# A change to a kernel

A Trainium2 kernel in Tile. Each change is traced through the code before it is run; then its result is given, and at the end why.

## The inputs

From the reference program:

~~~python
D_MODEL = 1024
BATCH = 1
SEQ = 2048
DEPTH = 1
CHUNK = 64
Q_BLOCK = 128
N_MEM = 256
EPS = 1e-6
FOX_HEADS = 8
FOX_HEAD_DIM = 64
FOX_WIDTH = FOX_HEADS * FOX_HEAD_DIM
GDN_HEADS = 4
GDN_HEAD_DIM = 128
GDN_WIDTH = GDN_HEADS * GDN_HEAD_DIM
CONV_K = 4
MEM_HEADS = 4
MEM_HEAD_DIM = 128
MEM_WIDTH = MEM_HEADS * MEM_HEAD_DIM
N_BRANCH = 3
BRANCH_WIDTH = 512
IN_SIZES = (FOX_WIDTH, FOX_WIDTH, FOX_WIDTH, FOX_HEADS, FOX_WIDTH,
            GDN_WIDTH, GDN_WIDTH, GDN_WIDTH, GDN_HEADS, GDN_HEADS, GDN_WIDTH,
            MEM_WIDTH, MEM_WIDTH,
            N_BRANCH * D_MODEL)
N_IN = sum(IN_SIZES)
kernel_name = 'hybrid_fox_gdn_memory_gated_merge'
_drawn_inputs = setup_inputs
def setup_inputs(seed: int = 0) -> dict:
    key = jax.random.key(seed)
    ks = jax.random.split(key, 16)
    f32 = jnp.float32
    x = jax.random.normal(ks[0], (BATCH, SEQ, D_MODEL), f32)
    mem = jax.random.normal(ks[1], (BATCH, N_MEM, D_MODEL), f32)
    norm_g = 1.0 + 0.02 * jax.random.normal(ks[2], (DEPTH, D_MODEL), f32)
    w_in = jax.random.normal(ks[3], (DEPTH, D_MODEL, N_IN), f32) * (D_MODEL ** -0.5)
    b_fg = 1.0 + 3.0 * jax.random.uniform(ks[4], (DEPTH, FOX_HEADS), f32)
    b_merge = 0.02 * jax.random.normal(ks[5], (DEPTH, N_BRANCH * D_MODEL), f32)
    conv_w = jax.random.normal(ks[6], (DEPTH, CONV_K, 3 * GDN_WIDTH), f32) * (CONV_K ** -0.5)
    a_log = jnp.log(jax.random.uniform(ks[7], (DEPTH, GDN_HEADS), f32, 1.0, 16.0))
    dt0 = jnp.exp(jax.random.uniform(ks[8], (DEPTH, GDN_HEADS), f32,
                                     float(np.log(1e-3)), float(np.log(1e-1))))
    dt_bias = dt0 + jnp.log(-jnp.expm1(-dt0))
    gdn_norm_g = 1.0 + 0.02 * jax.random.normal(ks[9], (DEPTH, GDN_HEAD_DIM), f32)
    mem_norm_g = 1.0 + 0.02 * jax.random.normal(ks[10], (DEPTH, D_MODEL), f32)
    w_mem_kv = jax.random.normal(ks[11], (DEPTH, D_MODEL, 2 * MEM_WIDTH), f32) * (D_MODEL ** -0.5)
    w_branch = jax.random.normal(ks[12], (DEPTH, N_BRANCH, BRANCH_WIDTH, D_MODEL), f32) * (BRANCH_WIDTH ** -0.5)
    w_out = jax.random.normal(ks[13], (DEPTH, D_MODEL, D_MODEL), f32) * (0.5 * D_MODEL ** -0.5)
    final_norm_g = 1.0 + 0.02 * jax.random.normal(ks[14], (D_MODEL,), f32)
    return {'x': x, 'mem': mem, 'norm_g': norm_g, 'w_in': w_in, 'b_fg': b_fg,
            'b_merge': b_merge, 'conv_w': conv_w, 'a_log': a_log, 'dt_bias': dt_bias,
            'gdn_norm_g': gdn_norm_g, 'mem_norm_g': mem_norm_g, 'w_mem_kv': w_mem_kv,
            'w_branch': w_branch, 'w_out': w_out, 'final_norm_g': final_norm_g}
def setup_inputs(seed=0):
    import zlib
    import numpy as np
    out = dict(_drawn_inputs(seed))
    spreads = {}
    factors = {'mem': 3.612,
     'norm_g': 8.0,
     'b_merge': 21.69,
     'gdn_norm_g': 64.0,
     'mem_norm_g': 8.0,
     'w_mem_kv': 3.419,
     'final_norm_g': 8.257}
    for name, (base, spread) in spreads.items():
        noise = np.random.default_rng([zlib.crc32(name.encode()), seed]).standard_normal(out[name].shape)
        drawn = base * np.exp(spread * noise) if base else spread * noise
        out[name] = __import__('jax').numpy.asarray(drawn.astype(out[name].dtype))
    for name, factor in factors.items():
        out[name] = (out[name] * factor).astype(out[name].dtype)
    return out
~~~

## The kernel

This version passes the check below. Parts that the changes do not touch are left out, as marked.

~~~python
import collections
import heapq
from contextlib import ExitStack
import concourse.bass as bass
import concourse.tile as tile
from concourse import mybir
from concourse.masks import make_identity
from concourse._compat import with_exitstack
F32 = mybir.dt.float32
F32R = mybir.dt.float32r
BF16 = mybir.dt.bfloat16
AF = mybir.ActivationFunctionType
ALU = mybir.AluOpType
AX = mybir.AxisListType
PSUM = bass.MemoryType.PSUM
DRAM = bass.MemoryType.DRAM
P = 128
EPS = 1e-6
INF = float("inf")
class Plan:
    LAT = 0.35
# ... lines 22 to 30 left out
    def at(self, t, fn):
        self.n += 1
        heapq.heappush(self.events, (t, self.n, fn))
    def op(self, eng, dur, after=0.0):
        start = max(self.t[eng], after)
        self.t[eng] = start + dur
        return start + dur + self.LAT
    def act(self, n, after=0.0):
        return self.op("act", 0.2 + 0.00083 * n, after)
    def dve(self, n, after=0.0):
        return self.op("dve", 0.08 + 0.00104 * n, after)
    def pool(self, n, after=0.0):
        return self.op("pool", 0.1 + 0.0022 * n, after)
    def dma(self, kb=0.0, after=0.0):
# ... lines 45 to 48 left out
    def add(self, gen):
        part = [gen, None]
        try:
            part[1] = next(gen)
        except StopIteration:
            return
        self.parts.append(part)
    def run(self, last):
        last = [last, next(last)]
        def when(part):
            w = part[1][0]
            return w() if callable(w) else w
        while self.parts or last or self.events:
# ... lines 62 to 75 left out
            except StopIteration:
                if part is last:
                    last = None
                else:
                    self.parts.remove(part)
class Feed:
    def __init__(self, pl, n):
        self.pl, self.left, self.asked = pl, n, collections.deque()
    def ask(self, load, use):
        self.asked.append((load, use))
        self.pump()
    def pump(self):
        while self.asked and self.left:
            load, use = self.asked.popleft()
            self.left -= 1
            tile, t = load()
            self.pl.at(t, lambda: self.landed(use, tile))
    def landed(self, use, tile):
        use(tile)
        self.left += 1
        self.pump()
class Stores:
    def __init__(self, pl):
        self.pl, self.q = pl, collections.deque()
    def ask(self, t, fn, tile=True):
        self.q.append((fn, tile))
        self.pl.at(t, lambda: self.go(fn))
    def go(self, fn):
        while any(f is fn for f, _ in self.q):
            self.q.popleft()[0]()
    def leave(self, n):
        while sum(tile for _, tile in self.q) > n:
            self.q.popleft()[0]()
class Ring:
    def __init__(self, pool, tag, n):
        self.pool, self.tag, self.free, self.i = pool, tag, [0.0] * n, 0
    def when(self):
        return self.free[self.i % len(self.free)]
    def take(self, name):
        k = self.i % len(self.free)
        self.i += 1
        self.free[k] = INF
        t = self.pool.tile([P, 512], F32, tag=self.tag, name=name, bufs=len(self.free))
        return t, k
    def done(self, k, t):
        self.free[k] = t
def later(*ws):
    return lambda: max(w() if callable(w) else w for w in ws)
# ... lines 124 to 126 left out
def tile_trunk(ctx, tc, x, mem, norm_g, w_in, w_lg, b_fg, b_mg, conv_w, a_log, dt_b,
               gdn_g, mem_g, w_kv, w_br, w_out, final_g, out):
    nc = tc.nc
    S, D = x.shape
    NM = mem.shape[0]
    KT = D // P
    NG = S // 512
    NCH = S // P
    CPS = min(8, NCH)
    NSET = NCH // CPS
    pl = Plan()
    const = ctx.enter_context(tc.tile_pool(name="const", bufs=1))
    dram = ctx.enter_context(tc.tile_pool(name="dram", bufs=1, space=DRAM))
# ... lines 140 to 143 left out
    ident = const.tile([P, P], F32, name="ident")
# ... lines 145 to 152 left out
    def move(dst, src, kb=0.0, after=0.0):
        nc.sync.dma_start(dst, src)
        return pl.dma(kb, after)
    def load_consts():
        move(gn_col, gdn_g)
        move(bmg, b_mg)
        nc.vector.tensor_scalar(bmg, bmg, 0.5, None, ALU.mult)
        move(cw, conv_w)
    Gt = const.tile([P, NCH, 4], F32, name="Gt")
    Bt = const.tile([P, NCH, 4], F32, name="Bt")
    WQ = const.tile([P, NCH, 4], F32, name="WQ")
    EGL = const.tile([P, NCH, 4], F32, name="EGL")
    dq = [dram.tile([P, 4, 512], F32, name=f"dq{g}") for g in range(NG)]
    dk = [dram.tile([P, 4, 512], F32, name=f"dk{g}") for g in range(NG)]
    dv = [dram.tile([P, 4, 512], F32, name=f"dv{g}") for g in range(NG)]
    dza = [dram.tile([P, 4, 512], F32, name=f"dza{g}") for g in range(NG)]
    dzb = [dram.tile([P, 4, 512], F32, name=f"dzb{g}") for g in range(NG)]
    dzm = [dram.tile([P, 4, 512], F32, name=f"dzm{g}") for g in range(NG)]
    dgq = [dram.tile([P, 4, 12, P], F32, name=f"dgq{g}") for g in range(NG)]
    dgt = [dram.tile([P, 24, 512], F32, name=f"dgt{g}") for g in range(NG)]
    dya = [dram.tile([P, 4, 512], F32, name=f"dya{g}") for g in range(NG)]
    dyb = [dram.tile([P, 4, 512], F32, name=f"dyb{g}") for g in range(NG)]
    dym = [dram.tile([P, 4, 512], F32, name=f"dym{g}") for g in range(NG)]
    dpt = [[dram.tile([P, 8, 512], F32, name=f"dpt{n}_{g}") for g in range(NG)] for n in range(3)]
    dF = dram.tile([2, 8, S], F32, name="dF")
    dG = [dram.tile([4, 512], F32, name=f"dG{g}") for g in range(NG)]
    dkq = [dram.tile([P, 8, P], F32, name=f"dkq{c}") for c in range(NCH)]
    dau = [dram.tile([P, 4, 2, P], F32, name=f"dau{c}") for c in range(NCH)]
# ... lines 181 to 187 stand in the diff
        r = pool.tile([P, n], F32, tag=tag + "r", name=tag + "r")
        nc.vector.reciprocal(r, s)
        t = pool.tile([P, n], F32, tag=tag + "t", name=tag + "t")
        nc.vector.tensor_mul(t, r, r)
        nc.vector.tensor_mul(t, t, src)
        nc.vector.tensor_scalar(t, t, -0.5, 1.5, ALU.mult, ALU.add)
        nc.vector.tensor_mul(dst, r, t)
        return pl.op("dve", 0.4, pl.op("act", 1.5, after))
    HA = list(range((NG + 1) // 2))
    HB = list(range((NG + 1) // 2, NG))
    sA, sB, sW = ExitStack(), ExitStack(), ExitStack()
    wp = sW.enter_context(tc.tile_pool(name="wp", bufs=2, side="right"))
    hpB = sB.enter_context(tc.tile_pool(name="hpB", bufs=1, side="right"))
    hpA = sA.enter_context(tc.tile_pool(name="hpA", bufs=1, side="right"))
    hh = [(hpA if g in HA else hpB).tile([P, KT, 512], F32R, name=f"hh{g}") for g in range(NG)]
    hl = [(hpA if g in HA else hpB).tile([P, KT, 512], F32R, name=f"hl{g}") for g in range(NG)]
    ps1 = ExitStack()
    psw = ps1.enter_context(tc.tile_pool(name="psw", bufs=3, space=PSUM))
    rg, rc = Ring(psw, "g", 3), Ring(psw, "c", 3)
    hready = [INF] * NG
    hhalf = [INF] * 2
    state = {"gates_a": False, "fox": False, "pv": 0}
    done = {}
    def load_x(pool, src, row, bufs):
        xt = pool.tile([P, D], F32, tag="xt", name="xt", bufs=bufs)
        return xt, move(xt, src[row: row + P, :], 512)
    def rms_transposed(pool, load, ntile, g_bc, hi, lo, col0, ring, batch, on_dve=(), parts=1):
        tend = 0.0
        for t0 in range(0, ntile, batch):
# ... lines 217 to 219 left out
            for t in range(t0, t0 + batch):
                xt, td = load(t)
                acc = ss[:, t - t0:t - t0 + 1]
# ... lines 223 to 237 left out
            rs = pool.tile([P, batch], F32, tag="rs", name="rs")
            t1 = rsqrt(pool, rs, ss, batch, "p0", t1)
            for t in range(t0, t0 + batch):
                xt = xts[t - t0]
                nc.vector.scalar_tensor_tensor(xt, xt, rs[:, t - t0:t - t0 + 1], g_bc, ALU.mult, ALU.mult)
                t2 = pl.dve(D, t1)
                for hf in range(KT // 4):
                    yield later(t2, ring.when), 0.44
                    pt, kb = ring.take("ptx")
                    pt = four(pt)
# ... lines 248 to 250 left out
                    sl = (slice(None), slice(hf * 4, hf * 4 + 4), slice(col0 + t * P, col0 + (t + 1) * P))
# ... lines 252 to 257 left out
    def load_w(src, nm, eng_lo=None):
        kt = src.shape[1]
        cell = []
        def load():
            raw = wp.tile([P, kt, P], F32, tag="wraw", name=f"wr_{nm}")
            return raw, move(raw, src, kt * 64)
        def use(raw):
# ... lines 265 to 288 left out
    def ev_copy(dst, i, eng="dve"):
        def f(g, ps):
            t = ev_tile("evc")
            if eng == "dve":
                nc.vector.tensor_copy(t, ps)
                e = pl.dve(512, pl.pe)
            else:
                nc.scalar.copy(t, ps)
                e = pl.act(512, pl.pe)
            outs.ask(e, lambda: move(dst[g][:, i, :], t, 256))
            return e
        return f
    def ev_silu2(dst, i):
        def f(g, ps):
            t = ev_tile("evt")
            nc.scalar.activation(t, ps, AF.Tanh, scale=0.5)
            nc.vector.scalar_tensor_tensor(t, t, 1.0, ps, ALU.add, ALU.mult)
            e = pl.dve(512, pl.act(512, pl.pe))
            outs.ask(e, lambda: move(dst[g][:, i, :], t, 256))
            return e
        return f
    def ev_gate(i):
        def f(g, ps):
            t = ev_tile("evg")
            nc.scalar.activation(t, ps, AF.Tanh, bias=bmg[:, i:i + 1], scale=0.5)
            e = pl.act(512, pl.pe)
            outs.ask(e, lambda: move(dgt[g][:, i, :], t, 256))
            return e
        return f
# ... lines 318 to 324 stand in the diff
                nc.vector.tensor_copy(xb[:, 0:3], prev[0][:, 512:515])
            prev[0] = xb
            nc.scalar.copy(xb[:, 3:515], ps)
            e = pl.act(512, pl.pe)
            t = ev_tile("evv")
            nc.vector.tensor_scalar(t, xb[:, 3:515], cw[:, wi, 3:4], None, ALU.mult)
            for j in range(3):
                nc.vector.scalar_tensor_tensor(t, xb[:, j:j + 512], cw[:, wi, j:j + 1], t, ALU.mult, ALU.add)
            nc.scalar.activation(t, t, AF.Silu)
            outs.ask(pl.act(512, pl.op("dve", 3.3, e)),
                     lambda: move(dgq[g][:, :, i, :], t.rearrange("p (c n) -> p c n", c=4), 256))
            return e
        return f
    def ev_silu(dst, i):
        def f(g, ps):
# ... lines 340 to 342 left out
            outs.ask(e, lambda: move(dst[g][:, i, :], t, 256))
            return e
        return f
    def part_norm():
        with tc.tile_pool(name="p0", bufs=2) as p0:
# ... lines 348 to 352 left out
            move(g_bc, norm_g.partition_broadcast(P), 512)
            first = [load_w(w_in[0], "in0")]
            x0 += [load_x(p0, x, t * P, 6) for t in (2, 3)]
            first.append(load_w(w_in[1], "in1"))
            load_consts()
            state["first"] = first
# ... lines 359 to 365 left out
    def part_logits():
        with tc.tile_pool(name="lg", bufs=1) as lg:
# ... lines 368 to 375 left out
            bias = lg.tile([64, 1], F32, name="lgb")
# ... lines 377 to 391 left out
            t0 = pl.op("dve", 3.0, pl.dma()) + 3.0
            for g in range(NG):
# ... lines 394 to 427 left out
                pt, kb = rg.take("ptlg")
                pt = four(pt)
# ... lines 430 to 455 left out
    NT = NM // P
# ... lines 457 to 462 left out
    def part_memory():
# ... lines 464 to 469 left out
        with tc.tile_pool(name="mn", bufs=1) as mn:
# ... lines 471 to 479 left out
        with tc.tile_pool(name="mm", bufs=2) as mp:
# ... lines 481 to 495 left out
    def part_vt(j, vt, t2):
        yield later(t2, rc.when), 0.22
        pt, kb = rc.take("ptkv")
# ... lines 499 to 518 left out
        prs = []
        for t2 in range(2):
# ... lines 521 to 532 left out
            pr = mp.tile([P, 2, NM], F32, tag="pr", name="pr")
# ... lines 534 to 542 left out
        for t2 in range(2):
# ... lines 544 to 558 left out
        po, kb = rc.take("pom")
# ... lines 560 to 569 left out
    def part_gdn_a():
        with tc.tile_pool(name="ga", bufs=2) as ga:
# ... lines 572 to 578 left out
            for c in range(NCH):
# ... lines 580 to 648 left out
                nc.gpsimd.affine_select(AU[:, :, 0, :], AU[:, :, 0, :], [[0, 4], [1, P]], ALU.is_gt, 0.0,
                                        base=0, channel_multiplier=-1)
# ... lines 651 to 663 left out
    def part_gdn_inv():
        with tc.tile_pool(name="gi", bufs=1) as gi:
# ... lines 666 to 683 left out
    def part_gdn_b():
        gbs = ExitStack()
        gb = gbs.enter_context(tc.tile_pool(name="gb", bufs=1))
# ... lines 687 to 691 left out
        st = {"S": St0, "lev": 0, "chain": 0, "out": 0}
# ... lines 693 to 755 left out
        def chain():
            yield pl.pe + 2.0, 0.0
            for c in range(NCH):
# ... lines 759 to 775 left out
                X = tmp("X", "ch", 3)
# ... lines 777 to 798 left out
                t2 = pl.dve(512, max(pl.pe + pl.LAT, ts))
# ... lines 800 to 806 left out
                st["S"] = Sn
                st["chain"] = c + 1
                pl.add(tail(c, pO, kb, zb))
        def tail(c, pO, kb, zb):
            g, cc = divmod(c, 4)
            so = gb.tile([P, 4], F32, tag="so", name="so")
            jk = gb.tile([P, P], F32, tag="jk2", name="jk2")
            for h in range(4):
                nc.scalar.activation(jk, pO[:, h], AF.Square, accum_out=so[:, h:h + 1])
            nc.vector.scalar_tensor_tensor(so, so, 1.0 / P, WQ[:, c, :], ALU.mult, ALU.add)
            t1 = pl.op("act", 1.4, pl.pe + pl.LAT)
            ro = gb.tile([P, 4], F32, tag="ro", name="ro")
            t1 = rsqrt(gb, ro, so, 4, "gb", t1)
            ob = tmp("ob", "ob", 1)
            nc.vector.tensor_tensor(ob, pO, bc(ro, P), ALU.mult)
            t1 = pl.dve(512, t1)
            rg.done(kb, t1)
            yield later(t1, rc.when), 0.44
            pR, kb = rc.take("pR")
            pR = four(pR)
            for h in range(4):
                nc.tensor.transpose(pR[:, h], ob[:, h], ident)
            nc.vector.scalar_tensor_tensor(zb, pR, gn_col, zb, ALU.mult, ALU.mult)
            e = pl.dve(512, pl.pe + pl.LAT)
            rc.done(kb, e)
            move(dyb[g][:, :, cc * P:(cc + 1) * P], zb, 256, e)
            st["out"] = c + 1
        pl.add(chain())
        pl.add(levels())
        yield (lambda: 0.0 if st["out"] == NCH else INF), 0.0
        gbs.close()
    def part_fox():
        yield (lambda: 0.0 if state["gates_a"] else INF), 0.0
# ... lines 840 to 876 stand in the diff
                nxt = raw(dk[0], "kr")
                for g in range(NG):
                    sl = slice(g * 512, (g + 1) * 512)
                    kr, t0 = nxt
# ... lines 881 to 893 stand in the diff
                for g in range(NG):
# ... lines 895 to 902 stand in the diff
                    vh = V[:, 4 * g:4 * g + 4, 0:64]
# ... lines 904 to 1072 stand in the diff
        yield from part_norm()
        yield from part_logits()
        yield from part_memory()
        yield from part_gdn_a()
        yield from part_gdn_inv()
        yield from part_gdn_b()
        yield from part_fox()
    class Job:
        def __init__(self, src, nm, groups, xs, evac, ready=None, eng_lo=None, mark=None, n=512):
            self.src, self.nm, self.groups, self.xs, self.evac, self.n = src, nm, groups, xs, evac, n
            self.ready, self.eng_lo, self.mark = ready or (lambda g: 0.0), eng_lo, mark
    def dense_jobs(jobs, ring, preload=None):
        loaded = preload or load_w(jobs[0].src, jobs[0].nm, jobs[0].eng_lo)
        for i, job in enumerate(jobs):
            cell = loaded
            for gi, g in enumerate(job.groups):
                dur = 0.68 * job.n / 512
                yield later(there(cell), lambda: job.ready(g), ring.when), dur
                wh, wl, _ = cell
                xh, xl = job.xs(g)
                ps, kb = ring.take(f"pd_{job.nm}_{g}")
                for k in range(wh.shape[1]):
                    mm3k(ps[:, 0:job.n], wh, wl, xh, xl, k)
                    if gi == 0 and k == 0 and i + 1 < len(jobs):
                        loaded = load_w(jobs[i + 1].src, jobs[i + 1].nm, jobs[i + 1].eng_lo)
                    if k < wh.shape[1] - 1:
                        yield 0.0, dur
                ring.done(kb, job.evac(g, ps))
                if job.mark:
                    outs.ask(pl.pe + 6.0, lambda g=g, m=job.mark: done.update({(m, g): True}), False)
    def hx(g):
        return hh[g], hl[g]
    def in_job(j, evac, groups=None, **kw):
        groups = range(NG) if groups is None else groups
        return Job(w_in[j], f"in{j}_{list(groups)[0]}", groups, hx, evac, **kw)
    def dense():
        first = state["first"]
        ps0 = []
        for v in range(2):
            cs = slice(256 * v, 256 * v + 256)
            for i in range(2):
                yield later(there(first[i]), lambda: hhalf[v], rd.when if v == 0 else 0.0), 0.34
                wh, wl, _ = first[i]
# ... lines 1116 to 1124 left out
        for g in range(1, NG):
            for i in range(2):
                wh, wl, _ = first[i]
# ... lines 1128 to 1163 left out
        W = {}
        wb_feed, y_feed = Feed(pl, 2), Feed(pl, 2)
        def load_wb(n, d):
            cell = W[n, d] = []
            def load():
                raw = bp.tile([P, 4, P], F32, tag="wbr", name="wbr", bufs=2)
                return raw, move(raw, w_br[n, d], 256)
            def use(raw):
# ... lines 1172 to 1177 left out
        def load_y1(n, g, k):
            cell = []
            def load():
                raw = bp.tile([P, 512], F32, tag="yr", name="yr", bufs=2)
                return raw, move(raw, src_y[n][g][:, k, :], 256)
            def use(raw):
# ... lines 1184 to 1191 left out
        def branch(n, g, ys, ring, evac, mid, then=None):
            for d in range(8):
# ... lines 1194 to 1199 left out
                wh, wl, _ = W[n, d]
                ps, kb = ring.take(f"pbr{n}_{g}")
                for k in range(4):
                    yield there(ys[k]), 0.68
                    yh, yl, _ = ys[k]
# ... lines 1205 to 1213 left out
        def load_gate(n, g, d, ahead=False):
# ... lines 1215 to 1222 left out
            return None if ahead else gates.pop((n, g, d))
        def gated(ps, ld):
            gt, pp = ld
            nc.vector.scalar_tensor_tensor(gt, gt, 1.0, ps, ALU.add, ALU.mult)
            e = pl.dve(512, pl.pe + pl.LAT)
            w = e
            if pp is not None:
# ... lines 1230 to 1235 left out
            return e
        for d in range(2):
            load_wb(1, d)
        nxt = [load_y(1, 0, range(4))]
        for d in range(2, 8):
            load_wb(1, d)
        seq = [(n, g) for n in (1, 2) for g in range(NG)]
        for i, (n, g) in enumerate(seq):
            def mid():
                if i + 1 < len(seq):
                    nxt.append(load_y(*seq[i + 1], range(4)))
# ... lines 1247 to 1260 stand in the diff
            for k in range(4):
                yield (lambda: 0.0 if (g, k) in ya else INF), 0.0
            yield from branch(0, g, [ya[g, k] for k in range(4)], rd, ev_dram, lambda: None)
            adone[g] = True
        yield (lambda: 0.0 if state["fox"] else INF), 0.0
        psf = ctx.enter_context(tc.tile_pool(name="psf", bufs=2, space=PSUM))
        ra, ro = Ring(psf, "a", 3), Ring(psf, "b", 3)
        f3 = ctx.enter_context(tc.tile_pool(name="f3", bufs=1))
        woh = f3.tile([P, KT, D], F32R, name="woh")
        wol = f3.tile([P, KT, D], F32R, name="wol")
        fg = f3.tile([P, D], F32, name="fg")
        wo = {}
        def load_wo():
# ... lines 1274 to 1277 left out
            move(fg, final_g.partition_broadcast(P), 512)
        pl.add(load_wo())
        merged = {}
        def halves(u, d, n, v, after):
            mh, ml = merged[u][0:2]
            nc.scalar.activation(mh[:, d:d + n], v, AF.Copy, scale=0.5)
            nc.vector.scalar_tensor_tensor(ml[:, d:d + n], v, 0.5, mh[:, d:d + n].bitcast(F32), ALU.mult, ALU.subtract)
# ... lines 1285 to 1287 left out
        def branch_half(u):
            g, v = divmod(u, 2)
            cs = slice(256 * v, 256 * v + 256)
# ... lines 1291 to 1298 left out
            for d in range(0, 8, 2):
# ... lines 1300 to 1305 left out
                for a in range(2):
                    for k in range(4):
                        yield there(W[0, d + a], ya[g, k]), 0.36
                        wh, wl, _ = W[0, d + a]
                        yh, yl, _ = ya[g, k]
# ... lines 1311 to 1322 left out
        def out_half(u):
            mh, ml, tm = merged.pop(u)
            for t in range(2):
# ... lines 1326 to 1348 left out
                rs = f3.tile([P, 1], F32, tag="rs3", name="rs3", bufs=2)
# ... lines 1350 to 1396 left out
def kernel(**inputs):
# ... lines 1398 to 1401 left out
    for name, a in _layout(inputs).items():
        arrays[f"in_{name}"] = a
        args.append(nc.dram_tensor(f"in_{name}", a.shape, mybir.dt.from_np(a.dtype), kind="ExternalInput").ap())
    S, D = arrays["in_x"].shape
    args.append(nc.dram_tensor("out_0", (S, D), F32, kind="ExternalOutput").ap())
# ... lines 1407 to 1410 left out
~~~

## The check

Each version is built for the chip and then run in the instruction-level simulator with its race detector on. The run must end, and the outputs must be finite and agree with the reference within bounds. A version can fail by a data race, a semaphore race, a deadlock, NaN or inf, wrong values, a read of memory that it has not written, or a refusal by the build. The simulator fills memory that was never written with NaN and refuses most reads of bytes that still belong to an earlier tile. Tile gives a tile its slot at its first write; tiles of one tag take their slots in the order in which the code first writes them, while other ready work may be reordered; a deadlock over slots is found when the kernel is built.

## Change 1, to the kernel above

~~~diff
--- before.py
+++ after.py
@@ -181,7 +181,8 @@
     dkv = [dram.tile([P, 8, P], F32, name=f"dkv{c}") for c in range(NCH)]
     dblk = [dram.tile([CPS * 16, 1024], F32, name=f"dblk{s}") for s in range(NSET)]
     dinv = [dram.tile([CPS * 16, 2, 1024], F32, name=f"dinv{s}") for s in range(NSET)]
-    dL = [dram.tile([256], F32, name=f"dL{n}") for n in range(8 * (S // 256))]
+    dL = [dram.tile([512], F32, name=f"dL{n}") for n in range(8 * NG)]
+    dR = [dram.tile([512], F32, name=f"dR{n}") for n in range(8 * NG)]
     def rsqrt(pool, dst, src, n, tag, after):
         s = pool.tile([P, n], F32, tag=tag + "s", name=tag + "s")
         nc.scalar.activation(s, src, AF.Sqrt)
@@ -318,7 +319,7 @@
     def ev_conv(i, wi):
         prev = [None]
         def f(g, ps):
-            xb = hpA.tile([P, 515], F32, tag="xb", name="xb", bufs=2)
+            xb = hpA.tile([P, 544], F32, tag="xb", name="xb", bufs=2)
             if g == 0:
                 nc.vector.memset(xb[:, 0:3], 0.0)
             else:
@@ -840,37 +841,43 @@
         ps1.close()
         fs = ExitStack()
         psx = fs.enter_context(tc.tile_pool(name="psx", bufs=2, space=PSUM))
-        rs, rp, ro = Ring(psx, "s", 2), Ring(psx, "p", 3), Ring(psx, "o", 1)
+        rs, rp, ro, rm = Ring(psx, "s", 2), Ring(psx, "p", 2), Ring(psx, "o", 1), Ring(psx, "m", 1)
         LAG = 2
-        XW = 1024
         fx = fs.enter_context(tc.tile_pool(name="fx", bufs=1))
-        mneg = fx.tile([P, P], BF16, name="mneg")
-        identb = fx.tile([P, P], BF16, name="identb")
+        KA = [fx.tile([P, S], F32R, name=f"KA{i}") for i in range(2)]
+        KB = [fx.tile([P, S], F32R, name=f"KB{i}") for i in range(2)]
+        QA = [fx.tile([P, 512], F32R, name=f"QA{i}") for i in range(2)]
+        QB = [fx.tile([P, 512], F32R, name=f"QB{i}") for i in range(2)]
+        blk = fx.tile([P, 4, P], F32, name="blk")
+        ones = fx.tile([P, P], F32R, name="ones")
+        mneg = fx.tile([P, P], F32, name="mneg")
         nc.gpsimd.memset(mneg, 0.0)
         nc.gpsimd.affine_select(mneg, mneg, [[-1, P]], ALU.is_ge, -1e30, base=0, channel_multiplier=1)
-        nc.vector.tensor_copy(identb, ident)
-        K1 = [fx.tile([P, S], F32R, name=f"K1_{i}") for i in range(2)]
-        K2 = [fx.tile([P, S], F32R, name=f"K2_{i}") for i in range(2)]
-        Q1 = [fx.tile([P, 256], F32R, name=f"Q1_{i}") for i in range(2)]
-        Q2 = [fx.tile([P, 256], F32R, name=f"Q2_{i}") for i in range(2)]
         for i in range(2):
             eng = nc.gpsimd if i else nc.vector
-            eng.memset(Q2[i][64:128].bitcast(F32), 0.0)
-            eng.memset(Q2[i][64:66].bitcast(F32), -1.0)
-            eng.memset(K2[i][64:128].bitcast(F32), 0.0)
-            eng.memset(K2[i][64:68].bitcast(F32), 1.0)
-        NU = NCH // 2
+            eng.memset(QA[i][64:128].bitcast(F32), 0.0)
+            eng.memset(QA[i][64:66].bitcast(F32), -1.0)
+            eng.memset(KA[i][64:128].bitcast(F32), 0.0)
+            eng.memset(KA[i][64:68].bitcast(F32), 1.0)
+            eng.memset(KA[i][96:104].bitcast(F32), -1.0)
+        nc.vector.memset(ones.bitcast(F32), 1.0)
+        nc.gpsimd.memset(blk, 1.0)
+        nc.gpsimd.affine_select(blk, blk, [[-2, 4], [0, P]], ALU.is_ge, 0.0, base=-96, channel_multiplier=1)
+        nc.gpsimd.affine_select(blk, blk, [[2, 4], [0, P]], ALU.is_ge, 0.0, base=97, channel_multiplier=-1)
+        mts = [fx.tile([P, 104], F32R, name=f"mt{i}") for i in range(2)]
+        for i in range(2):
+            nc.vector.memset(mts[i].bitcast(F32), 0.0)
         Vs = {}
-        kready, vready, qs_ready = {}, {}, {}
-        prob = {}
-        st = {"sc": 0, "pv": 0}
+        kready, vready, qready, mready = {}, {}, {}, {}
+        st = {"s": 0, "pv": 0}
+        NU = 8 * NG
         def prep():
             for h in range(8):
                 hp, hj = divmod(h, 2)
                 r = slice(64 * hj, 64 * hj + 64)
-                yield (lambda: 0.0 if st["sc"] >= NU * (h - 1) else INF), 0.0
-                K1h, K2h = K1[h % 2], K2[h % 2]
-                move(K2h[64:66].bitcast(F32), dF[:, h, :], 16)
+                yield (lambda: 0.0 if st["s"] >= NG * (h - 1) else INF), 0.0
+                KAh, KBh = KA[h % 2], KB[h % 2]
+                move(KAh[64:66].bitcast(F32), dF[:, h, :], 16)
                 def raw(src, nm):
                     t = fx.tile([64, 512], F32, tag="ld", name=nm, bufs=2)
                     return t, move(t, src[r, hp, :], 128)
@@ -881,13 +888,13 @@
                     yield t0, 0.0
                     if g + 1 < NG:
                         nxt = raw(dk[g + 1], "kr")
-                    nc.scalar.copy(K1h[0:64, sl], kr)
+                    nc.scalar.copy(KAh[0:64, sl], kr)
                     t1 = pl.act(512, pl.pe)
-                    nc.scalar.copy(K1h[64:128, sl], kr)
+                    nc.scalar.copy(KBh[0:64, sl], kr)
                     pl.act(512)
-                    nc.gpsimd.tensor_sub(K2h[0:64, sl], kr, K1h[0:64, sl].bitcast(F32))
+                    nc.gpsimd.tensor_sub(KBh[64:128, sl], kr, KAh[0:64, sl].bitcast(F32))
                     kready[h, g] = pl.pool(512, t1)
-                yield (lambda: 0.0 if st["pv"] >= NU * (h - 1) else INF), 0.0
+                yield (lambda: 0.0 if st["pv"] >= NG * (h - 1) else INF), 0.0
                 V = fx.tile([P, NCH, P], F32R, tag="Vs", name="Vs", bufs=2)
                 Vs[h] = V
                 nxt = raw(dv[0], "vr")
@@ -895,8 +902,8 @@
                     vr, t0 = nxt
                     if g + 1 < NG:
                         nxt = raw(dv[g + 1], "vr")
-                    yield later(t0, rs.when), 0.44
-                    pt, kb = rs.take("ptv")
+                    yield later(t0, rm.when), 0.44
+                    pt, kb = rm.take("ptv")
                     pt = four(pt)
                     for a in range(4):
                         nc.tensor.transpose(pt[:, a, 0:64], vr[:, a * P:(a + 1) * P], ident[0:64, 0:64])
@@ -904,169 +911,183 @@
                     nc.scalar.copy(vh, pt[:, :, 0:64])
                     nc.vector.tensor_sub(V[:, 4 * g:4 * g + 4, 64:128], pt[:, :, 0:64], vh.bitcast(F32))
                     t1 = pl.dve(256, pl.act(256, pl.pe))
-                    rs.done(kb, t1)
+                    rm.done(kb, t1)
                     vready[h, g] = t1
         qraw = {}
         def load_q(n):
-            if n >= 8 * NU:
+            if n >= NU:
                 return
-            h, u = divmod(n, NU)
+            h, G = divmod(n, NG)
             hp, hj = divmod(h, 2)
-            g, uc = divmod(u, 2)
-            qr = fx.tile([64, 256], F32, tag="qr", name="qr", bufs=2)
-            qraw[n] = qr, move(qr, dq[g][64 * hj:64 * hj + 64, hp, uc * 256:uc * 256 + 256], 64)
+            qr = fx.tile([64, 512], F32, tag="qr", name="qr", bufs=2)
+            qraw[n] = qr, move(qr, dq[G][64 * hj:64 * hj + 64, hp, :], 128)
         def split_q(n):
-            h, u = divmod(n, NU)
-            Q1h, Q2h = Q1[n % 2], Q2[n % 2]
+            h, G = divmod(n, NG)
+            QAn, QBn = QA[n % 2], QB[n % 2]
             qr, t = qraw.pop(n)
-            t0 = move(Q2h[66:68].bitcast(F32), dF[:, h, u * 256:(u + 1) * 256], 2)
-            nc.scalar.copy(Q1h[0:64], qr)
-            nc.scalar.copy(Q2h[0:64], qr)
-            t = max(t0, pl.op("act", 0.8, t))
-            if n < 2:
-                nc.vector.tensor_sub(Q1h[64:128], qr, Q1h[0:64].bitcast(F32))
-                qs_ready[n] = pl.dve(256, t)
-            else:
-                nc.gpsimd.tensor_sub(Q1h[64:128], qr, Q1h[0:64].bitcast(F32))
-                qs_ready[n] = pl.pool(256, t)
-        def scores():
+            t0 = move(QAn[66:68].bitcast(F32), dF[:, h, G * 512:(G + 1) * 512], 4)
+            nc.scalar.copy(QAn[0:64], qr)
+            nc.scalar.copy(QBn[64:128], qr)
+            t = max(t0, pl.op("act", 1.25, max(t, pl.pe)))
+            nc.gpsimd.tensor_sub(QBn[0:64], qr, QAn[0:64].bitcast(F32))
+            pl.pool(512, t)
+            qready[n] = t
+        def maxima():
             load_q(0)
             load_q(1)
-            yield qraw[0][1], 0.0
-            split_q(0)
-            for n in range(8 * NU):
-                h, u = divmod(n, NU)
-                g = u // 2
-                K1h, K2h, Q1h, Q2h = K1[h % 2], K2[h % 2], Q1[n % 2], Q2[n % 2]
-                yield (lambda: 0.0 if st["pv"] >= n - 1 else INF), 0.0
-                nmx = fx.tile([P, 2, 4], F32, tag="nmx", name="nmx", bufs=2)
-                mx = fx.tile([P, 2], F32, tag="mx", name="mx", bufs=2)
-                ls = fx.tile([P, 2], F32, tag="ls", name="ls", bufs=2)
-                rl = fx.tile([P, 2], F32, tag="rl", name="rl", bufs=2)
-                lsp = fx.tile([P, 2, 4], F32, tag="lsp", name="lsp", bufs=2)
-                prs = []
-                for j in range(2):
-                    i = 2 * u + j
-                    w_all = (i + 1) * P
-                    nck = (w_all + 511) // 512
-                    pr = fx.tile([P, S], F32, tag="pr", name="pr", bufs=4)
-                    qs = slice(j * P, (j + 1) * P)
-                    for ck in range(nck):
-                        ks = slice(ck * 512, min(w_all, ck * 512 + 512))
+            for n in range(NU):
+                h, G = divmod(n, NG)
+                KAh, QAn, mt = KA[h % 2], QA[n % 2], mts[n % 2]
+                yield later(lambda: qraw[n][1], lambda: 0.0 if st["s"] >= n - 1 else INF), 0.0
+                split_q(n)
+                load_q(n + 2)
+                nmx = fx.tile([P, 4, NG + 1], F32, tag="nmx", name="nmx", bufs=2)
+                nc.vector.memset(nmx, -3e38)
+                dg = fx.tile([P, 4, P], F32, tag="dg", name="dg", bufs=1)
+                for ck in range(G + 1):
+                    for j in range(4):
+                        ks = slice(ck * 512, ck * 512 + (512 if ck < G else (j + 1) * P))
                         w = ks.stop - ks.start
-                        yield later(lambda: qs_ready.get(n, INF), lambda: kready.get((h, ck), INF), rs.when), \
-                            2 * max(0.11, 0.00042 * w) + (0.06 if ck == nck - 1 else 0.0)
-                        ps, kb = rs.take("pss")
-                        nc.tensor.matmul(ps[:, 0:w], Q1h[:, qs], K1h[:, ks], start=True, stop=False)
-                        if ck == nck - 1:
-                            nc.tensor.matmul(ps[:, w - P:w], identb, mneg, start=False, stop=False)
-                        nc.tensor.matmul(ps[:, 0:w], Q2h[:, qs], K2h[:, ks], start=False, stop=True)
-                        nc.vector.tensor_scalar(pr[:, ks], ps[:, 0:w], 1.0, None, ALU.mult, ALU.max,
-                                                accum_out=nmx[:, j, ck:ck + 1])
-                        t1 = pl.dve(w, pl.pe + pl.LAT)
-                        rs.done(kb, t1)
-                    if j == 0 and n + 1 < 8 * NU:
-                        split_q(n + 1)
-                        load_q(n + 2)
-                    nc.vector.tensor_reduce(mx[:, j:j + 1], nmx[:, j, 0:nck], AX.X, ALU.max)
-                    nc.vector.tensor_scalar(mx[:, j:j + 1], mx[:, j:j + 1], -0.125, None, ALU.mult)
-                    t1 = pl.op("dve", 0.4, t1)
-                    pl.add(exps(n, j, w_all, pr, mx, lsp, ls, rl, prs, t1))
-                st["sc"] = n + 1
-        def exps(n, j, w, pr, mx, lsp, ls, rl, prs, t1):
-            ne = (w + XW - 1) // XW
-            for e in range(ne):
-                es = slice(e * XW, min(w, e * XW + XW))
-                yield t1 - 0.4, 0.0
-                nc.scalar.activation(pr[:, es], pr[:, es], AF.Exp, bias=mx[:, j:j + 1], scale=0.125,
-                                     accum_out=lsp[:, j, e:e + 1])
-                t1 = pl.act(es.stop - es.start, t1)
-            if ne > 1:
-                nc.vector.tensor_reduce(ls[:, j:j + 1], lsp[:, j, 0:ne], AX.X, ALU.add)
-            nc.vector.reciprocal(rl[:, j:j + 1], ls[:, j:j + 1] if ne > 1 else lsp[:, j, 0:1])
-            t2 = pl.op("dve", 0.3, t1)
-            prs.append((pr, t1))
-            if j == 1:
-                written[n] = move(dL[n].rearrange("(p j) -> p j", j=2), rl, 4, t2) + 9.0
-                prob[n] = prs
-        z_feed, written = Feed(pl, 2), {}
-        def finish(n, oT, r, hp, g, us):
+                        yield later(qready[n], lambda: kready.get((h, ck), INF), rs.when), max(0.11, 0.000455 * w)
+                        ps, kb = rs.take("psm")
+                        nc.tensor.matmul(ps[:, 0:w], QAn[0:68, j * P:(j + 1) * P], KAh[0:68, ks], start=True, stop=True)
+                        e = pl.pe + pl.LAT
+                        if ck == G:
+                            nc.vector.tensor_tensor(dg[:, j, :], ps[:, w - P:w], mneg, ALU.add)
+                            e = pl.dve(P, e)
+                            w -= P
+                        if w:
+                            nc.vector.tensor_reduce(nmx[:, j, ck:ck + 1], ps[:, 0:w], AX.X, ALU.max)
+                            e = pl.dve(w, e)
+                        rs.done(kb, e)
+                nc.vector.tensor_reduce(nmx[:, :, NG], dg, AX.X, ALU.max)
+                mx = fx.tile([P, 4], F32, tag="mx", name="mx", bufs=2)
+                nc.vector.tensor_reduce(mx, nmx, AX.X, ALU.max)
+                mv = mt[:, 96:104].rearrange("p (j s) -> p j s", s=2)
+                nc.vector.tensor_copy(mv[:, :, 0], mx)
+                nc.vector.tensor_sub(mv[:, :, 1], mx, mv[:, :, 0].bitcast(F32))
+                t1 = pl.op("dve", 1.3, e)
+                yield later(t1, rm.when), 0.12
+                pt, kb = rm.take("ptm")
+                nc.tensor.transpose(pt[0:104, 0:P], mt.bitcast(F32), ident)
+                nc.vector.tensor_tensor(QAn[96:104].rearrange("p (j n) -> p j n", j=4),
+                                        pt[96:104, 0:P].unsqueeze(1).to_broadcast([8, 4, P]), blk[96:104], ALU.mult)
+                mready[n] = pl.dve(512, pl.pe + pl.LAT)
+                rm.done(kb, mready[n])
+        z_feed = Feed(pl, 2)
+        def sums(n, oT, acc, ta):
+            h, G = divmod(n, NG)
+            hp, hj = divmod(h, 2)
+            r = slice(64 * hj, 64 * hj + 64)
+            yield ta - 0.3, 0.0
+            ah = fx.tile([P, 512], F32R, tag="ph", name="ah", bufs=LAG + 1)
+            al = fx.tile([P, 512], F32R, tag="pl", name="al", bufs=LAG + 1)
+            nc.vector.tensor_copy(ah, acc)
+            nc.vector.tensor_sub(al, acc, ah.bitcast(F32))
+            t1 = pl.op("dve", 1.0, ta)
+            yield later(t1, rm.when), 0.46
+            pL, kb = rm.take("pL")
+            nc.tensor.matmul(pL, ones, ah, start=True, stop=False)
+            nc.tensor.matmul(pL, ones, al, start=False, stop=True)
+            Ls = fx.tile([1, 512], F32, tag="Ls", name="Ls", bufs=1)
+            nc.scalar.copy(Ls, pL[0:1])
+            t1 = pl.act(512, pl.pe + pl.LAT)
+            rm.done(kb, t1)
+            yield t1 + 1.5, 0.0
+            t1 = move(dL[n], Ls, 2)
+            yield t1 + 1.5, 0.0
+            lr = fx.tile([P, 4], F32, tag="lr", name="lr", bufs=2)
+            t1 = move(lr, dL[n].rearrange("(p j) -> p j", j=4), 2)
+            yield t1 + 1.5, 0.0
+            rl = fx.tile([P, 4], F32, tag="rl", name="rl", bufs=2)
+            nc.vector.reciprocal(rl, lr)
+            t1 = pl.op("dve", 0.2, pl.pe)
+            yield t1 + 1.5, 0.0
+            t1 = move(dR[n].rearrange("(p j) -> p j", j=4), rl, 2)
+            yield t1 + 4.0, 0.0
             def load():
-                za = fx.tile([64, 256], F32, tag="za", name="za", bufs=2)
-                move(za, dza[g][r, hp, us], 64)
-                zl = fx.tile([64, 256], F32, tag="zl", name="zl", bufs=2)
-                return (za, zl), move(zl, dL[n].partition_broadcast(64), 64)
+                za = fx.tile([64, 512], F32, tag="za", name="za", bufs=2)
+                move(za, dza[G][r, hp, :], 128)
+                zl = fx.tile([64, 512], F32, tag="zl", name="zl", bufs=2)
+                return (za, zl), move(zl, dR[n].partition_broadcast(64), 128)
             def use(zz):
                 za, zl = zz
                 nc.gpsimd.tensor_mul(oT, oT, za)
-                nc.gpsimd.tensor_mul(oT.rearrange("d (j p) -> d j p", j=2), oT.rearrange("d (j p) -> d j p", j=2),
-                                     zl.rearrange("d (p j) -> d j p", j=2))
-                t = pl.pool(512)
-                pl.at(t, lambda: store(t))
+                nc.gpsimd.tensor_mul(oT, oT, zl)
+                t = pl.pool(512, pl.pool(512, pl.pe))
+                pl.at(t + 0.5, lambda: store(t))
             def store(t):
-                move(dya[g][r, hp, us], oT, 64, t)
-                state["pv"] = n + 1
-            pl.at(written.pop(n), lambda: z_feed.ask(load, use))
+                move(dya[G][r, hp, :], oT, 128, t)
+                state["pv"] = max(state["pv"], n + 1)
+                stored.add(n)
+            z_feed.ask(load, use)
+        stored = set()
         def values():
-            for n in range(8 * NU):
-                h, u = divmod(n, NU)
-                hp, hj = divmod(h, 2)
-                g, uc = divmod(u, 2)
-                r = slice(64 * hj, 64 * hj + 64)
-                us = slice(uc * 256, uc * 256 + 256)
-                yield (lambda: max(t for _, t in prob[n]) if n in prob else INF), 0.0
-                prs = prob.pop(n)
-                yield ro.when, 0.0
-                po, ko = ro.take("po")
-                po = po[:, 0:256]
+            for n in range(NU):
+                h, G = divmod(n, NG)
+                KAh, KBh, QAn, QBn = KA[h % 2], KB[h % 2], QA[n % 2], QB[n % 2]
+                NT = 4 * G + 4
+                yield (lambda: mready.get(n, INF)), 0.0
+                acc = fx.tile([P, 512], F32, tag="acc", name="acc", bufs=2)
+                ta = 0.0
                 held = []
-                def pv(v, ph, plo):
-                    last = v == u
-                    for b in range(2):
-                        dst = po[:, P:256] if last and b == 1 else po
-                        src = slice(256, 384 if last else 512) if b else slice(0, 256)
-                        Vk = Vs[h][:, 2 * v + b, :]
-                        nc.tensor.matmul(dst, Vk, ph[:, src], start=(v == 0 and b == 0), stop=False)
-                        if v or b:
-                            nc.tensor.matmul(dst, Vk, plo[:, src], start=False, stop=False)
-                for v in range(u + 1 + LAG):
-                    if v <= u:
-                        last = v == u
-                        yield rp.when, 0.33 if last else 0.44
-                        pt, kb = rp.take("ptp")
-                        for b in range(2):
-                            for j in range(2):
-                                if last and b == 1 and j == 0:
-                                    continue
-                                o0 = 256 * b if last and b == 1 else 256 * b + P * j
-                                nc.tensor.transpose(pt[:, o0:o0 + P],
-                                                    prs[j][0][:, (2 * v + b) * P:(2 * v + b + 1) * P], ident)
-                        w = 384 if last else 512
+                po = None
+                for t in range(NT + LAG):
+                    if t < NT:
+                        c0 = max(0, t - 4 * G) * P
+                        w = 512 - c0
+                        ks = slice(t * P, (t + 1) * P)
+                        yield rp.when, 2 * max(0.11, 0.000455 * w)
+                        ps, kb = rp.take("pst")
+                        nc.tensor.matmul(ps[:, 0:w], KAh[:, ks], QAn[:, c0:512], start=True, stop=False)
+                        nc.tensor.matmul(ps[:, 0:w], KBh[:, ks], QBn[:, c0:512], start=False, stop=True)
+                        p = fx.tile([P, 512], F32, tag="p", name="p", bufs=3)
+                        nc.scalar.activation(p[:, 0:w], ps[:, 0:w], AF.Exp, scale=0.125)
+                        t1 = pl.act(w, pl.pe + pl.LAT)
+                        rp.done(kb, t1)
+                        if t >= 4 * G:
+                            nc.gpsimd.affine_select(p[:, 0:P], p[:, 0:P], [[1, P]], ALU.is_ge, 0.0, base=0,
+                                                    channel_multiplier=-1)
+                            t1 = pl.op("pool", 0.5, t1)
                         ph = fx.tile([P, 512], F32R, tag="ph", name="ph", bufs=LAG + 1)
-                        plo = fx.tile([P, 512], F32R, tag="pl" if v else "pl0", name="plo", bufs=LAG + 1 if v else 1)
-                        nc.scalar.copy(ph[:, 0:w], pt[:, 0:w])
-                        nc.vector.tensor_sub(plo[:, 0:w], pt[:, 0:w], ph[:, 0:w].bitcast(F32))
-                        t1 = pl.dve(w, pl.act(w, pl.pe + pl.LAT))
-                        rp.done(kb, t1)
-                        if v == 0:
+                        plo = fx.tile([P, 512], F32R, tag="pl" if t else "pl0", name="plo", bufs=LAG + 1 if t else 1)
+                        nc.scalar.copy(ph[:, 0:w], p[:, 0:w])
+                        t2 = pl.act(w, t1)
+                        nc.vector.tensor_sub(plo[:, 0:w], p[:, 0:w], ph[:, 0:w].bitcast(F32))
+                        t2 = pl.dve(w, t2)
+                        if t:
+                            nc.gpsimd.tensor_add(acc[:, c0:512], acc[:, c0:512], p[:, 0:w])
+                            ta = pl.pool(w, max(ta, t1))
+                        else:
                             plo0 = plo
-                        held.append((v, ph, plo, t1))
-                    if v >= LAG:
-                        v0, ph, plo, t1 = held.pop(0)
-                        yield later(t1, lambda: vready.get((h, v0 // 2), INF)), 0.44
-                        pv(v0, ph, plo)
-                nc.tensor.matmul(po, Vs[h][:, 0, :], plo0[:, 0:256], start=False, stop=True)
-                yield (lambda: 0.0 if state["pv"] >= n - 1 else INF), 0.0
-                oT = fx.tile([64, 256], F32, tag="oT", name="oT", bufs=2)
+                            nc.vector.tensor_copy(acc, p)
+                            ta = pl.op("dve", 0.35, t1)
+                        held.append((t, c0, w, ph, plo, t2))
+                        if t == NT - 1:
+                            st["s"] = n + 1
+                    if t >= LAG:
+                        t0, c0, w, ph, plo, t2 = held.pop(0)
+                        if po is None:
+                            yield ro.when, 0.0
+                            po, ko = ro.take("po")
+                        yield later(t2, lambda: vready.get((h, t0 // 4), INF)), 2 * max(0.11, 0.000455 * w)
+                        Vk = Vs[h][:, t0, :]
+                        nc.tensor.matmul(po[:, c0:512], Vk, ph[:, 0:w], start=(t0 == 0), stop=False)
+                        if t0:
+                            nc.tensor.matmul(po[:, c0:512], Vk, plo[:, 0:w], start=False, stop=False)
+                nc.tensor.matmul(po, Vs[h][:, 0, :], plo0, start=False, stop=True)
+                yield (lambda: 0.0 if n < OB or n - OB in stored else INF), 0.0
+                oT = fx.tile([64, 512], F32, tag="oT", name="oT", bufs=OB)
                 nc.scalar.activation(oT, po[64:128], AF.Copy, scale=0.5)
                 nc.vector.scalar_tensor_tensor(oT, po[0:64], 0.5, oT, ALU.mult, ALU.add)
-                ro.done(ko, pl.dve(256, pl.act(256, pl.pe + pl.LAT)))
-                finish(n, oT, r, hp, g, us)
+                ro.done(ko, pl.dve(512, pl.act(512, pl.pe + pl.LAT)))
                 st["pv"] = n + 1
+                pl.add(sums(n, oT, acc, ta))
+        OB = 3
         pl.add(values())
-        pl.add(scores())
+        pl.add(maxima())
         pl.add(prep())
-        yield (lambda: 0.0 if state["pv"] == 8 * NU else INF), 0.0
+        yield (lambda: 0.0 if state["pv"] == NU else INF), 0.0
         fs.close()
         state["fox"] = True
     def part_side():
@@ -1247,14 +1268,13 @@
             yield from branch(n, g, nxt.pop(0), rd, ev_dram, mid, seq[i + 1] if i + 1 < len(seq) else None)
         def fox_at(n):
             return lambda: 0.0 if state["pv"] >= n else INF
-        NU = NCH // 2
         ya = {}
         adone = [False] * NG
         def load_ya():
             for g in range(NG):
                 yield (lambda: 0.0 if g < 2 or adone[g % 2] else INF), 0.0
                 for k in range(4):
-                    yield fox_at((2 * k + 1) * NU + 2 * g + 2), 0.0
+                    yield fox_at((2 * k + 1) * NG + g + 1), 0.0
                     ya[g, k] = load_y(0, g, [k])[0]
         pl.add(load_ya())
         for g in range(min(2, NG)):
~~~

### Trace

1. Hunks in order.
- H1: `dL` becomes 32 DRAM tiles of 512 floats (NG = 4); new `dR`, same shape.
- H2: `xb` in `hpA` widens from 515 to 544 columns.
- H3: PSUM rings become s 2, p 2, o 1, m 1. New tiles `KA`, `KB` [128,2048], `QA`, `QB` [128,512], `blk`, `ones`, fp32 `mneg`, `mts`; new memsets and selects; NU = 32.
- H4: key split into `KA`/`KB`.
- H5: V transposes move from ring `rs` to `rm`.
- H6: `scores`/`exps`/`finish` replaced by `maxima`, `sums`, a new `values`; tags dg, acc, p, ah/al (on ph/pl), Ls, lr, oT with 3 slots.
- H7: `fox_at` index rewritten.

2. H1, H2. `dL[n]`, `dR[n]` are indexed n < 32. `xb` is written at 0:515 and read at `j:j + 512` (j ≤ 2), `3:515` and `512:515`; columns 515 to 543 are never touched. Growth is 116 bytes per tile row.

3. PSUM. Old rings 2+3+1 = 6 banks, new 2+2+1+1 = 6, each tile 2 KiB.

4. SBUF in `fx`, KiB per partition. New: KA/KB 32, QA/QB 8, blk 2, ones+mneg 1, mts 0.8, ld 4, Vs 16, qr 4, dg 2, acc 4, p 6, ph 6, pl 6, pl0 2, Ls 2, za 4, zl 4, oT 6: about 110. Old: K 32, Q 4, pr 32, ld 4, Vs 16, qr 2, ph/pl/pl0 14, za/zl/oT 6: about 110.5. The pool does not grow.

5. Coverage before first read. `KA` rows 0:64 come from `scalar.copy`, 64:128 from memset, 64:66 from `dF`. `KB` 0:64 copy, 64:128 `tensor_sub`. `QA` 0:64 copy, 64:128 memset, 66:68 DMA, 96:104 the masked product. `QB` both halves in `split_q`. `mts` is zeroed whole. `nmx` is memset; `dg[:, j]` is written for all four j at ck == G. At t = 0, c0 = 0, so `p`, `plo0` and `acc` are full width. Memset starts are 64 and 96, quadrant starts.

6. Score algebra. KA·QA = kh·qh + F(−1) + (1)F − Σ rows 96:104; KB·QB = kh·ql + kl·qh. `blk` keeps p − 96 − 2j ≥ 0 and 97 − p + 2j ≥ 0, so rows 96+2j, 97+2j for block j. The transpose puts `mt` column 96+2j+s (hi, lo of the max of block j) on row 96+2j+s, and the product leaves it only on block j's columns. With KA = −1 there, each query loses its own max. `tensor_tensor` has one PSUM input and one SBUF input, both at partition 96: legal.

7. The max. `ps` has queries on partitions. `mneg` is built with `[[-1, P]]`, multiplier 1: p − i ≥ 0 keeps 0, else −1e30, so later keys are excluded. For G = 0, j = 0: w = 128, then w = 0, only `dg` counts. For G = 3, j = 3, ck = 3: w = 512, 384 columns reduced plus `dg`. `mx` is therefore the causal max only.

8. Does `Exp` see only causal scores? `nc.scalar.activation(p[:, 0:w], ps[:, 0:w], AF.Exp, scale=0.125)` runs on the whole diagonal tile; `affine_select(p[:, 0:P], ...)` masks after it. The old code added `mneg` in PSUM before the exponential; that matmul is gone. Non-causal entries carry 0.125·(s − max) with no upper bound. Size: h has scale 8 (`norm_g` × 8), `w_in` has variance 1/1024, so q and k entries have deviation about 8; q·k has deviation 8·64 = 512, and 64 after the 0.125. fp32 exp overflows above about 88.7. At n = 0, t = 0, query 0 has one causal key, so s − max has deviation about 90 over 127 later keys: roughly 16% exceed 88.7. Early queries of all eight heads do likewise. +inf is written into `p` on the first tile. The check lists NaN or inf on the way as a failure.

9. Does the inf survive? The select keeps i − p ≥ 0 (query ≥ key) and fills 0.0 elsewhere; it replaces rather than multiplies. `ph`, `plo`, `acc` are traced after it, so Tile orders them behind it. The outputs would stay finite; the inf exists in `p` between the activation and the select, and the select reads it.

10. Value loop. n = 0: NT = 4, c0 = 0, 128, 256, 384. n = 3: NT = 16, c0 = 0 until t = 12, then rising to 384. `po` starts at t0 = 0 with `start=True` over 512 columns. The Trainium skill, "PSUM — Partial Sum Buffer", states that later matmuls without the first flag add where the bit is set; all 512 are set, and `po` owns its bank. `vready[h, t0 // 4]` indexes g ≤ G.

11. Double buffers. `split_q(n)` waits for `st["s"] >= n - 1`, set after the last score matmul of n − 2, the last reader of `QA[n % 2]`. `prep` waits for `st["s"] >= NG * (h - 1)`, head h − 2 finished. `load_q(n + 2)` follows `split_q(n)`, which frees that qr slot. At n = 0, the old order loaded q2 after `split_q(1)`; now q0's reads are traced first, which suffices.

12. Shared tags ph/pl, 3 slots. `values` holds at most three: tiles t, t−1, t−2 before the pop, and the yield sits before the matmuls. `ah` can be a fourth allocation at that yield; it needs the slot of t−2, freed by value matmuls that need `po` (ring o, freed by `oT` of n − 1, already traced) and V. A V transpose on `rm` traced after `pL` would queue behind `ah`'s matmul, but V for the head is normally prepared a head ahead. A cycle is possible, not shown.

13. `sums`. `move(dL[n], Ls, 2)` pairs a 1-D [512] destination with a [1, 512] source; whether the builder accepts the rank difference is not in the printed lines. `lr` and `dR` use the same `(p j)` view, so query order is preserved, and `zl` matches `oT` columns. `ones` gives column sums of `acc` over keys. `oT` has 3 slots guarded by `stored`; `acc` has 2 with no guard, but `sums(n)` reads it right after its first yield.

14. H7. Head 2k+1, group g is n = (2k+1)·4 + g; the wait needs n + 1. k = 3, g = 3 gives 32 = NU. `state["pv"]` takes a max; stores of the even head are four units earlier and forced by the `stored` guard of depth 3.

15. Partition bases. `tensor_sub(KBh[64:128], kr, KAh[0:64])` has both inputs at 0, the form of the old Q1 split; `scalar.copy(QBn[64:128], qr)` mirrors the old K1 copy. The matmul with 68 rows starts at partition 0 on both operands.

16. Weighing. Build risks (steps 12, 13) would come first but are only possible. The overflow of step 8 is certain with these inputs on every schedule, at the first diagonal tile. If only outputs were examined, step 9 would let it through. The forecast is an inf on the way from the unmasked `Exp`.

Verdict before the run: it produces NaN or inf (chance of passing: 22 in 100).

### Result

The version produced NaN or inf.

~~~text
NonfiniteError: dt.float32@pst_12258_set:[[512, 128], [1, 512]]_acted has 1603 nonfinite elements, 2.44598388671875%
~~~

## Trying a fix

Step 8 found this fault: `pst` is the score tile whose Exp result is flagged. The message's 1603 elements are 2.446% of 128 × 512, but 19.7% of one diagonal block's 8128 non-causal entries. The causal mask must precede Exp.

~~~diff
--- before.py
+++ after.py
@@ -854,4 +854,7 @@
         nc.gpsimd.memset(mneg, 0.0)
         nc.gpsimd.affine_select(mneg, mneg, [[-1, P]], ALU.is_ge, -1e30, base=0, channel_multiplier=1)
+        mnegt = fx.tile([P, P], BF16, name="mnegt")
+        nc.gpsimd.memset(mnegt, 0.0)
+        nc.gpsimd.affine_select(mnegt, mnegt, [[1, P]], ALU.is_ge, -1e30, base=0, channel_multiplier=-1)
         for i in range(2):
             eng = nc.gpsimd if i else nc.vector
@@ -1043,11 +1046,11 @@
                         nc.tensor.matmul(ps[:, 0:w], KBh[:, ks], QBn[:, c0:512], start=False, stop=True)
                         p = fx.tile([P, 512], F32, tag="p", name="p", bufs=3)
+                        t1 = pl.pe + pl.LAT
+                        if t >= 4 * G:
+                            nc.vector.tensor_tensor(ps[:, 0:P], ps[:, 0:P], mnegt, ALU.add)
+                            t1 = pl.dve(P, t1)
                         nc.scalar.activation(p[:, 0:w], ps[:, 0:w], AF.Exp, scale=0.125)
-                        t1 = pl.act(w, pl.pe + pl.LAT)
+                        t1 = pl.act(w, t1)
                         rp.done(kb, t1)
-                        if t >= 4 * G:
-                            nc.gpsimd.affine_select(p[:, 0:P], p[:, 0:P], [[1, P]], ALU.is_ge, 0.0, base=0,
-                                                    channel_multiplier=-1)
-                            t1 = pl.op("pool", 0.5, t1)
                         ph = fx.tile([P, 512], F32R, tag="ph", name="ph", bufs=LAG + 1)
                         plo = fx.tile([P, 512], F32R, tag="pl" if t else "pl0", name="plo", bufs=LAG + 1 if t else 1)
~~~

Keys lie on partitions, so the transposed mask puts about -1e30 on later keys and `Exp` gives zero there; causal entries stay near or below zero. The add has one PSUM input and a 4-byte PSUM output. `mnegt` costs 256 bytes per partition, leaving `fx` below the old pool by count. A changed schedule, or a value error the early stop hid, remains possible; a pass is likelier. Chance of passing: 75 in 100.

The patched version passed the check.

The run confirms that the patched version builds and ends with finite, agreeing outputs in the simulator; it was not run on a chip. It cures the fault: no inf is formed. It gives up the change's masking on Pool after `Exp`; on diagonal tiles `Exp` now waits for a Vector add. "The causal mask must precede Exp" is too strong: bounding those scores first and keeping the select would also avoid the inf.

## Why change 1 failed

The deciding rule comes from the check and the message: NaN or inf counts as a failure, and the simulator rejects the nonfinite `Exp` result itself. Before the change, the matmul of `identb, mneg` masked the scores in PSUM before `Exp`.

By the code only the checker objects: the select fills these positions with 0.0 before `ph`, `plo` and `acc` read `p`, and it replaces values. The failing version was not run on a chip.

The trace in hindsight. Step 8 decided it. Its size estimate (512, 64, 90, 16%) recomputes, but covers q·k for query 0 and omits the `dF` term; the share that overflowed was nearer 20% if the flagged tile is a diagonal one, so that term, from left-out lines, may matter. Step 9's finite outputs were not shown by a run. The doubts of step 12 (slot cycle on ph/pl and `rm`) and step 13 (`move(dL[n], Ls, 2)`) are settled for the build and the simulator: the failing version built, and the patched version keeps those lines and passes. Step 13 rested on unprinted builder behaviour, step 15 on likeness to old code.

To carry over. When a softmax rewrite moves a mask from before the exponential to after it, check whether the subtracted max covers the masked entries; if not, size their exponent, bias terms included, against the fp32 limit of about 88.7.
